# A change to a kernel

A Trainium2 kernel in raw Bass. Each change is traced through the code before it is run; then its result is given, and at the end why.

## The inputs

From the reference program:

~~~python
D_MODEL = 1024
BATCH = 1
SEQ = 1024
DEPTH = 2
SC_GROUPS = 8
SC_GROUP_DIM = 64
SC_WIDTH = SC_GROUPS * SC_GROUP_DIM
CONV_WIDTH = 3
ATT_HEADS = 8
HEAD_DIM = 64
IDX_HEADS = 4
IDX_DIM = 64
TOPK_MAX = 256
Q_BLOCK = 128
ROT_DIM = HEAD_DIM // 4
ROPE_THETA = 500000.0
IDX_SCALE = (IDX_HEADS * IDX_DIM) ** -0.5
ATT_SCALE = HEAD_DIM ** -0.5
SG_GROUPS = 8
SG_GROUP_DIM = 64
SG_WIDTH = SG_GROUPS * SG_GROUP_DIM
SG_CHUNK = 128
GLA_HEADS = 4
GLA_DK = 64
GLA_DV = 128
GLA_RANK = 16
GLA_CHUNK = 64
GATE_NORMALIZER = 16.0
D_FF = 2816
EPS = 1e-6
LN_EPS = 1e-5
N_EVEN = (DEPTH + 1) // 2
N_ODD = DEPTH // 2
EVEN_SIZES = (3 * SC_WIDTH, ATT_HEADS * HEAD_DIM, HEAD_DIM, HEAD_DIM, IDX_HEADS * IDX_DIM, IDX_DIM, IDX_HEADS)
EVEN_COLS = int(sum(EVEN_SIZES))
EVEN_SPLIT = tuple(int(c) for c in np.cumsum(EVEN_SIZES)[:-1])
EVEN_MIX = SC_WIDTH + ATT_HEADS * HEAD_DIM
ODD_COLS = int(sum(ODD_SIZES))
ODD_SPLIT = tuple(int(c) for c in np.cumsum(ODD_SIZES)[:-1])
def setup_inputs(seed: int = 0) -> dict:
    key = jax.random.key(seed)
    ks = iter(jax.random.split(key, 32))
    def nrm(shape, scale):
        return jax.random.normal(next(ks), shape, jnp.float32) * scale
    def gain(shape):
        return 1.0 + nrm(shape, 0.1)
    x = nrm((BATCH, SEQ, D_MODEL), 1.0)
    offsets = jax.random.randint(next(ks), (BATCH, 1), 0, 1024, dtype=jnp.int32)
    positions = jnp.arange(SEQ, dtype=jnp.int32)[None, :] + offsets
    return {
        'x': x,
        'positions': positions,
        'ev_norm': gain((N_EVEN, D_MODEL)),
        'ev_w_in': nrm((N_EVEN, D_MODEL, EVEN_COLS), D_MODEL ** -0.5),
        'sc_conv_w': nrm((N_EVEN, CONV_WIDTH, SC_WIDTH), CONV_WIDTH ** -0.5),
        'q_norm': gain((N_EVEN, HEAD_DIM)),
        'k_norm': gain((N_EVEN, HEAD_DIM)),
        'ev_w_out': nrm((N_EVEN, EVEN_MIX, D_MODEL), EVEN_MIX ** -0.5),
        'od_norm': gain((N_ODD, D_MODEL)),
        'od_w_in': nrm((N_ODD, D_MODEL, ODD_COLS), D_MODEL ** -0.5),
        'sg_ln_g': gain((N_ODD, SG_WIDTH)),
        'sg_ln_b': nrm((N_ODD, SG_WIDTH), 0.1),
        'sg_w': nrm((N_ODD, SG_GROUPS, SG_CHUNK, SG_CHUNK), SG_CHUNK ** -0.5),
        'sg_b': gain((N_ODD, SG_GROUPS, SG_CHUNK)),
        'gla_w_gate': nrm((N_ODD, GLA_RANK, GLA_HEADS * GLA_DK), GLA_RANK ** -0.5),
        'gla_b_gate': nrm((N_ODD, GLA_HEADS * GLA_DK), 0.1),
        'gla_o_norm': gain((N_ODD, GLA_DV)),
        'od_w_out': nrm((N_ODD, ODD_MIX, D_MODEL), ODD_MIX ** -0.5),
        'ffn_norm': gain((DEPTH, D_MODEL)),
        'ffn_w_up': nrm((DEPTH, D_MODEL, 2 * D_FF), D_MODEL ** -0.5),
        'ffn_conv_w': nrm((DEPTH, CONV_WIDTH, 2 * D_FF), CONV_WIDTH ** -0.5),
        'ffn_conv_b': nrm((DEPTH, 2 * D_FF), 0.01),
        'ffn_w_down': nrm((DEPTH, D_FF, D_MODEL), D_FF ** -0.5),
    }
def setup_inputs(seed=0):
    import zlib
    import numpy as np
    out = dict(_drawn_inputs(seed))
    spreads = {}
    factors = {'q_norm': 5.163, 'k_norm': 4.957, 'gla_b_gate': 4.522, 'ffn_conv_b': 6.054}
    for name, (base, spread) in spreads.items():
        noise = np.random.default_rng([zlib.crc32(name.encode()), seed]).standard_normal(out[name].shape)
        drawn = base * np.exp(spread * noise) if base else spread * noise
        out[name] = __import__('jax').numpy.asarray(drawn.astype(out[name].dtype))
    for name, factor in factors.items():
        out[name] = (out[name] * factor).astype(out[name].dtype)
    return out
~~~

## The kernel

This version passes the check below. Parts that the changes do not touch are left out, as marked.

~~~python
from contextlib import ExitStack
import concourse.bass as bass
from concourse import mybir
F32 = mybir.dt.float32
F16 = mybir.dt.float16
I32 = mybir.dt.int32
U8 = mybir.dt.uint8
ALU = mybir.AluOpType
ACT = mybir.ActivationFunctionType
AX_X = mybir.AxisListType.X
P = 128
D = 1024
T = 1024
KT = D // P
NB = T // P
HALF = 512
W_SCALE = 256.0
W_UNSCALE = 1.0 / W_SCALE
# ... lines 19 to 21 left out
HEADS, HD = 8, 64
IH = 4
TOPK = 256
# ... lines 25 to 34 left out
NCH = T // GC
# ... lines 36 to 40 left out
FT = D_FF // P
TM_STEPS = 5
ROPE_STEPS = 19
CAUSAL_FILL = -3.0e38
PENALTY = 2.0 ** 100
BY_DVE = [4, 3]
ACT_GROUPS = [7, 2], [6, 5]
# ... lines 48 to 58 stand in the diff
_n = 0
for _k, _v in VEC_ROWS.items():
    VEC_AT[_k] = _n
    _n += _v
NVEC = _n
POOL_NORMS = (1, 3)
def build(nc, t, out):
    ctx = ExitStack()
    with ctx:
# ... lines 68 to 71 left out
        ps = ctx.enter_context(nc.psum_tensor("ps", [P, 8, HALF], F32))
        def pair(i):
            return ps[:, 2 * i:2 * i + 2, :].rearrange("p a b -> p (a b)")
        xT = sb("xT", [P, KT, T])
# ... lines 76 to 79 left out
        work = sb("work", [P, 4, T])
# ... lines 81 to 87 left out
        vec = sb("vec", [P, NVEC])
# ... lines 89 to 93 left out
        def view(at, shape, dt=F32):
# ... lines 95 to 97 left out
            words = n if dt == F32 or dt == I32 else n // 2
# ... lines 99 to 135 left out
        tw_raw = [stage[:, 0, 0:EV_TM], stage[:, 1, 0:EV_TM]] + [view(at, [EV_TM]) for at in TW_RAW[2:]]
        TW_BY_DVE = (0, 1, 2, 3, 4)
        TW_BY_POOL = (5, 6, 7)
        score_at = [0]
        for b in range(NB):
            score_at.append(score_at[-1] + P * (b + 1))
        score = [view(8736 + score_at[b], [P * (b + 1)]) for b in range(NB)]
# ... lines 143 to 148 stand in the diff
        o_tok = work[:, 3, 0:512]
        equal_row = work[:, 2, :]
        small = sb("small", [P, 64])
        sums = small[:, 40:56].rearrange("p (b h) -> p b h", h=HEADS)
        low2 = small[:, 36:38]
        (S_V, S_CAND, S_COUNT, S_NEG, S_TAKE, S_NEGI, S_NEAR, S_TRY, S_BACK) = range(9)
        srch = sb("srch", [P, 9, 8])
        srch_i = srch[:].bitcast(I32)
        flag_rows = att.bitcast(U8).rearrange("p a b -> p (a b)"), work[:, 0:2, :].bitcast(U8).rearrange("p a b -> p (a b)")
        sign_row = stat[:].bitcast(F16).rearrange("p a b -> p (a b)")
        flags, signs = [], []
        for _c, _b in enumerate(SEARCH):
            _at = sum(P * (x + 1) for x in SEARCH[:_c])
# ... lines 162 to 165 left out
        class Rows:
            def __init__(self, rows):
                self.rows = rows
            def __getitem__(self, at):
                _, k, cols = at
# ... lines 171 to 226 left out
        w_parts, w_split, unit_done = sem("w_parts"), sem("w_split"), sem("unit_done")
# ... lines 228 to 237 left out
        early_added, EARLY0 = rope_act, 7
# ... lines 239 to 241 left out
        top_step, mask_ready = sem("top_step"), sem("mask_ready")
        cand_ready, act_counted = sem("cand_ready"), sem("act_counted")
# ... lines 244 to 247 left out
        a_cg, a_prod, a_tap, a_step, a_f, a_hi, a_mix = (
            sem("a_cg"), sem("a_prod"), sem("a_tap"), sem("a_step"), sem("a_f"), sem("a_hi"), sem("a_mix"))
# ... lines 250 to 285 left out
        unit0, ring0 = {}, {}
# ... lines 287 to 292 left out
        for name, count, ring in order:
# ... lines 294 to 301 left out
        GROUPS = [(0, 6), (6, 6), (12, 4), (16, 6)]
# ... lines 303 to 309 left out
        DOWN_AT = {(layer, g): 10 + layer * (20 + 8 * (len(GROUPS) - 1)) + 8 * g for layer in range(2) for g in range(len(GROUPS))}
        OD_AT = DOWN_AT[0, len(GROUPS) - 1] + 10
        X_ALL = DOWN_AT[1, len(GROUPS) - 1] + 10
        ITEMS = []
# ... lines 314 to 375 left out
        def raw_of(p, u):
# ... lines 377 to 379 left out
            at = n * (ITEMS[p][2] % 2) if n <= HALF else 0
            return stage[:, u, at:at + n]
        def raw_pair(p):
# ... lines 383 to 385 left out
            at = n * (ITEMS[p][2] % 2) if n <= HALF else 0
# ... lines 387 to 399 left out
        def diag_at(p, b, hh):
            at = 2 * (NB * p + b) + hh
# ... lines 402 to 426 left out
        for b in range(NB):
            for h in range(HEADS):
                for s0 in range(0, b + 1, 4):
                    add_tile(b, h, s0, min(b + 1, s0 + 4))
                if h == OUT_AFTER and b >= 1:
# ... lines 432 to 438 stand in the diff
                dst = [m[:, 4:8, b * P:(b + 1) * P] for m in (mix_hi, mix_lo)]
            else:
                dst = [m[:, h % 2, s0 * P:s1 * P].rearrange("p (k m) -> p k m", m=P) for m in (pT_hi, pT_lo)]
            return dst, ps[:, bank, 0:(s1 - s0) * P].rearrange("p (k m) -> p k m", m=P)
        def sq_base(n):
            return 8 + 10 * (n - 1)
        def half_of(row, hf):
            return row[:, hf * HALF:(hf + 1) * HALF]
# ... lines 447 to 456 left out
        def _(sp):
# ... lines 458 to 464 left out
            at = VEC_AT
# ... lines 466 to 472 left out
            ):
                sp.dma_start(vrows[at[name]:at[name] + VEC_ROWS[name], :], src).then_inc(vec_landed, 16)
# ... lines 475 to 499 left out
            def ffn_stream(layer):
# ... lines 501 to 510 left out
                sp.wait_ge(unit_done, ring0[("ev_out", "od_out")[layer]] + 1)
# ... lines 512 to 514 left out
                sp.wait_ge(w_split, unit0[f"up{layer}"] + 2)
# ... lines 516 to 527 left out
                if layer == 0:
                    for n, (kind, i) in enumerate(WOVEN, unit0["down0c_and_tm"]):
                        row = stage[:, n % 2, :]
# ... lines 531 to 563 left out
        def _(pool):
# ... lines 565 to 577 left out
            G = nc.gpsimd
# ... lines 579 to 625 left out
            def split_ring(n, u, words, ring):
                s = u % 2
                split(n, s, stage[:, s, 0:words], w_scaled[:, 0:words], w_hi[:, s, 0:words], w_lo[:, s, 0:words], ring)
            def split_section(name, units_in_body, bodies, words=lambda u: 1024, peeled=0, after_two=None):
                for u in range(peeled):
                    r = ring0[name] + u
                    if u == 2 and after_two is not None:
                        after_two()
                    split_ring(unit0[name] + u, u, words(u), r if r >= 2 else None)
                if peeled and bodies == 1:
                    return
                with pool.Fori(0, bodies - (1 if peeled else 0)) as i:
                    for u in range(units_in_body):
                        split_ring(unit0[name] + peeled + u + i * units_in_body, u, words(u),
                                   ring0[name] + peeled + u + i * units_in_body)
# ... lines 641 to 648 left out
            def norm_lows(n, m0=0, m1=2 * KT):
                for m in range(m0, m1):
                    hf, k = divmod(m, KT)
                    if low_by_pool(n, k):
                        pool.wait_ge(hhi_ready, 16 * n + m + 1)
                        cols = slice(hf * HALF, (hf + 1) * HALF)
# ... lines 655 to 705 left out
            def split_woven(down_words):
                for n, (kind, i) in enumerate(WOVEN, unit0["down0c_and_tm"]):
# ... lines 708 to 724 left out
                    else:
                        words = down_words if kind == "down" else KT * P
# ... lines 727 to 730 left out
            def ffn_split(layer):
# ... lines 732 to 757 left out
                for m in range(KT):
                    split_ring(unit0["down1c"] + m, m, nf * P, ring0["down1c"] + m)
# ... lines 760 to 766 left out
                nc.gpsimd.tensor_tensor(tw_lo[:, k, :], w_scaled[:, 0:EV_TM], tw_hi[:, k, :], ALU.subtract).then_inc(tw_split_pool, 1)
            pool.wait_ge(gain_landed, 32)
            nc.gpsimd.tensor_copy(qk_gain[:, 0:HEADS * HD].rearrange("p (h d) -> p h d", d=HD),
                                  qk_raw[:, 0:HD].unsqueeze(1).broadcast_to([P, HEADS, HD])).then_inc(gain_made, 1)
            nc.gpsimd.tensor_copy(qk_gain[:, HEADS * HD:], qk_raw[:, HD:2 * HD]).then_inc(gain_made, 1)
# ... lines 772 to 779 stand in the diff
                pool.wait_ge(ranked, b - 1)
                nc.gpsimd.tensor_scalar(s, s, value, -PENALTY, ALU.is_le, ALU.mult).then_inc(pick_step, 1)
                pool.wait_ge(pick_step, 2 * (b - 2) + 1)
                nc.gpsimd.tensor_tensor(s, s, capped[:, 0:L], ALU.add).then_inc(pick_step, 1)
                pool.wait_ge(pick_step, 2 * (b - 2) + 2)
                nc.gpsimd.tensor_tensor(s[:, 1:L], s[:, 1:L], capped[:, 0:L - 1], ALU.subtract).then_inc(picked, 1)
            split_section("ev_out", 2, 3, words=lambda u: (KT - EARLY_KS) * P)
            split_tail("ev_out", 6, (KT - EARLY_KS) * P)
            ffn_split(0)
            split_section("od_r_b", 2, 1, peeled=2)
            pool.wait_ge(wm_copied, 2)
            nc.gpsimd.affine_select(out=wmT, in_=wmT, compare_op=ALU.is_ge, fill=0.0, base=0,
                                    pattern=[[0, SG_GROUPS], [1, P]], channel_multiplier=-1).then_inc(wm_ready, 1)
            pool.wait_ge(odd_landed, 16 * 7)
            pool.wait_ge(w_split, unit0["od_r_b"] + 2)
# ... lines 795 to 802 left out
            for j in range(6):
# ... lines 804 to 807 left out
                if j == 2:
# ... lines 809 to 812 left out
                    pool.wait_ge(unit_done, ring0["od_out_a"])
# ... lines 814 to 821 left out
        def _(pe):
# ... lines 823 to 877 left out
            def wait_half(n, hf):
                by_dve, by_pool = h_parts(n, hf)
# ... lines 880 to 898 left out
            def three_pass(slot, nk, hi, lo, k0, out2, first, last_unit, operand_waits={}):
                for k in range(nk):
                    if k0 + k in operand_waits:
                        pe.wait_ge(*operand_waits[k0 + k])
                    wh = k_of(w_hi[:, slot, :], 8)[:, k, :]
                    wl = k_of(w_lo[:, slot, :], 8)[:, k, :]
                    for pss, (w, a) in enumerate(((wh, hi), (wh, lo), (wl, hi))):
                        for hf in range(2):
                            last = mm(out2[:, hf * HALF:(hf + 1) * HALF], w,
                                      a[:, k0 + k, hf * HALF:(hf + 1) * HALF],
                                      start=(first and k == 0 and pss == 0),
                                      stop=(last_unit and k == nk - 1 and pss == 2))
                return last
# ... lines 912 to 937 left out
            def ffn(layer):
# ... lines 939 to 972 left out
                def down():
                    f0, nf = GROUPS[-1]
                    at = DOWN_AT[layer, len(GROUPS) - 1]
                    name, p0, early = f"down{layer}c", 2 * bank_set(f0 + nf - 2), 10 - nf
                    def part(m, k0, k1):
# ... lines 978 to 1063 left out
            def odd():
# ... lines 1065 to 1183 left out
                def half_unit(piece):
                    j, part = divmod(piece, 2)
# ... lines 1186 to 1329 left out
            for b in range(2):
                for k in range(KT):
                    if b == 0:
                        if k in TW_BY_DVE:
                            pe.wait_ge(tw_split_dve, TW_BY_DVE.index(k) + 1)
                        else:
                            pe.wait_ge(tw_split_pool, TW_BY_POOL.index(k) + 1)
# ... lines 1337 to 1366 left out
            for n in range(12):
                pe.wait_ge((a_cg, a_prod, a_f)[n % 3], 1)
                if n >= 4:
                    i0, g0 = divmod(n - 4, 3)
                    pe.wait_ge((a_cg, a_prod, a_f)[g0], i0 + (2, 2, 3)[g0])
                pe.wait_ge(w_split, unit0["ev_sc"] + n + 1)
                three_pass(n % 2, 8, h_hi, h_lo, 0, pair(n % 4), True, True).then_inc(unit_done, 1)
            pe.wait_ge(a_mix, EARLY_KS)
# ... lines 1375 to 1390 stand in the diff
                    for rows in (k_hh, k_ll):
                        last = mm(dst[:, c:min(L, c + HALF)], q_st[:, h, b * P:(b + 1) * P],
                                  rows[:, c:min(L, c + HALF)], start=(rows is k_hh), stop=(rows is k_ll))
                last.then_inc(s_done, 1)
            def turn(b, h):
                if h is None:
                    pe.wait_ge(o_ready, b + 1)
                else:
                    pe.wait_ge(exp_done, HEADS * b + h + 1)
# ... lines 1400 to 1407 left out
            def weigh(n):
                b, h = divmod(n, HEADS)
# ... lines 1410 to 1414 left out
                        last = mm(ps[:, 6, h * HD:(h + 1) * HD], p_[:, h % 2, s * P:(s + 1) * P], v_[:, s, :],
                                  start=(s == 0 and pss == 0), stop=(s == b and pss == 2))
                last.then_inc(pv_done, 1)
            for m in range(EARLY_ALONE):
                early_unit(m)
# ... lines 1420 to 1431 stand in the diff
                if h == OUT_AFTER and b >= 1:
                    turn(b - 1, None)
                if n >= 2:
                    weigh(n - 2)
            weigh(HEADS * NB - 2)
            weigh(HEADS * NB - 1)
            turn(NB - 1, None)
            pe.wait_ge(a_mix, 4)
            with pe.Fori(0, 3) as i:
                for mi in range(2):
                    pe.wait_ge(x_added, i * 2 + (EV_AT + 1 + mi))
                    pe.wait_ge(w_split, i * 2 + (unit0["ev_out"] + 1 + mi))
                    three_pass(mi, KT - EARLY_KS, mix_hi, mix_lo, EARLY_KS, pair(mi), True, True,
                               {4: (p_lo, len(tiles))} if mi == 0 else {}).then_inc(unit_done, 1)
# ... lines 1446 to 1452 left out
        def _(act):
# ... lines 1454 to 1460 left out
            def square_tokens(b):
# ... lines 1462 to 1464 left out
                A(work[:, b % 2, :], x_tok[:, b, :], ACT.Square, accum_out=rms8[:, b:b + 1]).then_inc(sq_ready, 1)
                act.wait_ge(sq_ready, b + 1)
                A(rms8[:, b:b + 1], rms8[:, b:b + 1], ACT.Sqrt, bias=eps[:, 0:1], scale=1.0 / D).then_inc(tok_rms, 1)
            def su_scale(layer, p):
                q = su_of(layer, p)
                act.wait_ge(su_landed, X0 + 32 * (q + 1))
                A(raw_pair(p), raw_pair(p), ACT.Copy, scale=W_SCALE).then_inc(su_scaled, 1)
# ... lines 1472 to 1477 left out
            def first_raw_high(layer, u):
                q = su_of(layer, FIRST)
                act.wait_ge(su_scaled, X0 + q + 1)
                act.wait_ge(unit_done, ring0[f"up{layer}"])
# ... lines 1482 to 1488 left out
            def su_hi_raw(layer, p):
# ... lines 1490 to 1493 left out
                if p < 2:
                    act.wait_ge(unit_done, ring0[f"plain{layer}"] + 2 * p + 2)
# ... lines 1496 to 1506 left out
            def tw_high(k):
                act.wait_ge(x_landed[k], 32)
                A(tw_hi[:, k, :], tw_raw[k], ACT.Copy, scale=W_SCALE).then_inc(tw_hi_made, 1)
# ... lines 1510 to 1513 left out
            def first_high(m):
                hf, k = divmod(m, KT)
                act.wait_ge(hf_ready, m + 1)
                A(h_hi[:, k, hf * HALF:(hf + 1) * HALF], ps[:, 4 + m % 4, :], ACT.Copy,
                  scale=vec[:, VEC_AT["ev_norm"] + k:VEC_AT["ev_norm"] + k + 1]).then_inc(hhi_ready, 1)
# ... lines 1519 to 1544 left out
            def square_half(n, base, hf, mi):
                act.wait_ge(x_added, 2 + base + 7 + 2 * hf + mi)
                act.wait_ge(sq_added, sq_base(n) + 5 + mi)
                A(half_of(work[:, mi, :], hf), half_of(xT[:, 6 + mi, :], hf), ACT.Square).then_inc(sq_ready, 1)
            def root(n, hf):
                act.wait_ge(ssq_summed, 2 * (n - 1) + hf + 1)
                A(rms8[:, 4 * hf:4 * hf + 4], ps[:, 6, 4 * hf:4 * hf + 4], ACT.Sqrt, bias=eps[:, 0:1], scale=1.0 / D).then_inc(rms_ready, 1)
# ... lines 1552 to 1567 left out
            def tm_copy(b):
# ... lines 1569 to 1577 left out
                A(tm[:, b % 2, :], src[:, 0:EV_TM], ACT.Copy, scale=W_UNSCALE).then_inc(tm_copied, 1)
            def tm_rms(b):
                act.wait_ge(tm_step, TM_STEPS * b + 1)
                A(rms9[:, b % 2, 0:9], small[:, 16 * (b % 2):16 * (b % 2) + 9], ACT.Sqrt, bias=eps[:, 0:1],
                  scale=1.0 / HD).then_inc(rms9_ready, 1)
# ... lines 1583 to 1619 left out
            relu(NB - 2, 1, 2, 3)
            relu(NB - 1, 0, 1, 2, 3)
            A(small[:, 60:61], eps[:, 0:1], ACT.Copy).then_inc(a_cg, 1)
            def mixer_gate(i):
                act.wait_ge(unit_done, ring0["ev_sc"] + 3 * i + 1)
# ... lines 1625 to 1657 stand in the diff
                for tile in head_tiles[b, h]:
                    (hi, lo), turned = turned_parts(tile)
                    act.wait_ge(p_turned, tile + 1)
                    A(hi, turned, ACT.Copy).then_inc(p_hi, 1)
            for n in range(HEADS * NB + 1):
                b, h = divmod(n, HEADS)
                if n < HEADS * NB:
                    act.wait_ge(masked_max, n + 1)
                    A(att[:, h % 2, 0:P * (b + 1)], att[:, h % 2, 0:P * (b + 1)], ACT.Exp, bias=low2[:, h % 2:h % 2 + 1], scale=-1.0,
                      accum_out=sums[:, b % 2, h:h + 1]).then_inc(exp_done, 1)
                if n >= 1:
                    b, h = divmod(n - 1, HEADS)
# ... lines 1670 to 1679 left out
            def ffn(layer):
                norm(1 + 2 * layer, (EV_AT, OD_AT)[layer])
                c0 = FT * layer
                def top_high(n, op):
                    act.wait_ge(t_made, X0 + 5 * layer + n)
                    act.wait_ge(su_read, X0 + su_of(layer, FIRST) + 1)
                    at = (8, 0, 12, 4)[op]
                    hi = top_hi[:, op] if op < 3 else b_of(h_hi, 0, 1)
                    A(hi, plain_h[:, at:at + 4, :], ACT.Copy).then_inc(t_hi, 1)
                def tap2(f, g):
                    s = bank_set(f)
                    if f < 3:
                        act.wait_ge(unit_done, ring0[f"up{layer}"] + 2 * f + g + 1)
# ... lines 1693 to 1703 left out
                    A(work[:, 2 * s + g, :], pair(2 * s + g), ACT.Identity, bias=fvec[:, layer, f + (6 + g) * FT:f + (6 + g) * FT + 1],
                      scale=fvec[:, layer, f + (4 + g) * FT:f + (4 + g) * FT + 1]).then_inc(tap2_done, 1)
# ... lines 1706 to 1711 left out
                def keep(row, half, src):
                    A(work[:, row, half * HALF:(half + 1) * HALF], src, ACT.Copy).then_inc(kept, 1)
# ... lines 1714 to 1735 left out
                def late_high(f):
                    act.wait_ge(prod_done, 7 * (cross_of(layer, ITEMS.index(("up", f + 1)) - 1) + 1))
# ... lines 1738 to 1790 left out
            def odd():
# ... lines 1792 to 1800 left out
                def tm(b, par, b1):
                    act.wait_ge(otm_done, b1)
                    after_register_wait()
                    A(vv[:, bass.ds(b, 1), :].rearrange("p a c -> p (a c)"), ps[:, 2 * par, :], ACT.Gelu, scale=W_UNSCALE,
                      accum_out=vstat[:, 0, bass.ds(b, 1)]).then_inc(otm_gelu, 1)
                    A(gv[:, bass.ds(b, 1), :].rearrange("p a c -> p (a c)"), ps[:, 2 * par + 1, :], ACT.Copy,
                      scale=W_UNSCALE).then_inc(otm_copied, 1)
# ... lines 1808 to 1810 left out
                    A(work[:, par, 0:SG], vv[:, bass.ds(b, 1), :].rearrange("p a c -> p (a c)"), ACT.Square,
                      accum_out=vstat[:, 2, bass.ds(b, 1)]).then_inc(otm_sq, 1)
# ... lines 1813 to 1819 left out
                G = 1.0 / GATE_NORM
# ... lines 1821 to 1829 left out
                def gate_exps(p):
# ... lines 1831 to 1834 left out
                    A(chunk_decay[:, p, :], cum[p].rearrange("p (n c) -> p n c", c=GC)[:, :, GC - 1], ACT.Exp,
                      scale=G).then_inc(decay_ready, 1)
# ... lines 1837 to 1907 left out
                def square_out(h):
                    act.wait_ge(go_done, h + 1)
                    src = pair(HEAD_PAIR[h])
                    for b in range(NB):
                        last = A(stat[:, h % 2, b * P:(b + 1) * P], src[:, b * P:(b + 1) * P], ACT.Square,
                                 accum_out=gla_rms[:, h, b:b + 1])
# ... lines 1914 to 1945 left out
        def _(dve):
# ... lines 1947 to 1981 left out
            def first_low(m):
                hf, k = divmod(m, KT)
                cols = slice(hf * HALF, (hf + 1) * HALF)
# ... lines 1985 to 2016 left out
            def norm(n, gain, name, pairs):
# ... lines 2018 to 2023 left out
                def low(m):
                    hf, k = divmod(m, KT)
                    if not low_by_pool(n, k):
                        dve.wait_ge(hhi_ready, 16 * n + m + 1)
                        cols = slice(hf * HALF, (hf + 1) * HALF)
                        V.tensor_tensor(h_lo[:, k, cols], h_f32(n, m), h_hi[:, k, cols], ALU.subtract).then_inc(h_ready, 1)
                def slot_free(m):
                    by_dve, by_pool = h_parts(n, m // KT)
# ... lines 2032 to 2036 left out
                at = 2 if n == 2 else 3
# ... lines 2038 to 2095 left out
            def tm_rotate(b):
                cur = tm[:, b % 2, :]
                at = [TM_STEPS * b + 1]
                def st(ins):
                    ins.then_inc(tm_step, 1)
                    at[0] = at[0] + 1
                    dve.wait_ge(tm_step, at[0])
# ... lines 2103 to 2134 left out
            def add_index(b, *heads):
                L = P * (b + 1)
                for h in heads:
# ... lines 2138 to 2142 left out
                    else:
                        dve.wait_ge(idx_added, n)
                        V.scalar_tensor_tensor(out=score[b][:], in0=relu_buf[:, n % 2, 0:L], scalar=iw_tok[:, b, h:h + 1],
                                               in1=score[b][:], op0=ALU.mult, op1=ALU.add).then_inc(idx_added, 1)
# ... lines 2147 to 2164 left out
            V.memset(small[:, 58:59], 0.0).then_inc(a_f, 2)
            V.memset(small[:, 61:62], 0.0).then_inc(a_prod, 1)
            steps[0] = 0
            def ts_(ins):
                ins.then_inc(top_step, 1)
                steps[0] += 1
                dve.wait_ge(top_step, steps[0])
            def all_causal(b):
                L = P * (b + 1)
                if b:
                    ts_(V.memset(score[b][:, 0:L - P], 0.0))
                ts_(V.tensor_scalar(score[b][:, L - P:L], causal_add[:], -PENALTY / CAUSAL_FILL, None, ALU.mult))
# ... lines 2177 to 2182 stand in the diff
            def step_(ins):
                ins.then_inc(top_step, 1)
                steps[0] += 1
                return steps[0]
            def search_begin():
                V.memset(srch[:, S_V, 0:NS], 0.0)
                for b in SEARCH:
# ... lines 2190 to 2195 stand in the diff
                ts_(V.tensor_scalar(srch[:, S_NEG, 0:NS], srch[:, S_COUNT, 0:NS], float(TOPK), None, ALU.is_lt))
                V.memset(srch[:, S_BACK, 0:ND], TOPK - 0.5)
                for c, b in enumerate(BY_ACT, ND):
                    V.memset(srch[:, S_BACK, c:c + 1], float(2 * TOPK - 1 - P * (b + 1)))
                ts_(V.tensor_copy(srch_i[:, S_NEGI, 0:NS], srch[:, S_NEG, 0:NS]))
# ... lines 2201 to 2210 stand in the diff
                                       op1=ALU.bitwise_xor).then_inc(cand_ready, 1)
            def search_bit(bit, between):
                dve.wait_ge(cand_ready, 2 * bit + 1)
                shift = SEARCH_BITS - 2 - bit
# ... lines 2215 to 2225 stand in the diff
                dve.wait_ge(act_counted, 2 * bit + 2)
                dve.wait_ge(top_step, counted)
                took = step_(take(late_cols))
                dve.wait_ge(top_step, took)
                next_candidates(bit, late_cols)
            def resolve_limits():
                v, near, tr_, back = (srch_i[:, r, allc] for r in (S_V, S_NEAR, S_TRY, S_BACK))
                neg = srch_i[:, S_NEG, allc]
                dve.wait_ge(cand_ready, 2 * SEARCH_BITS + 1)
                ts_(V.tensor_scalar(v, srch_i[:, S_CAND, allc], 0, None, ALU.bitwise_xor))
                ts_(V.tensor_scalar(srch_i[:, S_V, acols], srch_i[:, S_V, acols], SIGN_BIT, None, ALU.bitwise_xor))
                ts_(V.tensor_scalar(near, v, 0xFF800000 - 2 ** 32, None, ALU.bitwise_and))
                ts_(V.scalar_tensor_tensor(out=srch[:, S_NEAR, allc], in0=srch[:, S_NEAR, allc], scalar=2.0 ** -23,
                                           in1=srch[:, S_V, allc], op0=ALU.mult, op1=ALU.add))
                V.tensor_copy(srch[:, S_TRY, allc], srch[:, S_NEAR, allc])
                ts_(V.tensor_copy(srch[:, S_BACK, allc], srch[:, S_V, allc]))
                V.copy_predicated(tr_, neg, v)
                ts_(V.copy_predicated(back, neg, near))
            def count_part(row, part, op=ALU.is_ge):
                for c in range(3 * part, 3 * part + 3):
                    ins = count(row, SEARCH[c], c, op, last=1)
                if part:
                    ts_(ins)
                else:
                    step_(ins)
            def resolve_take():
                ts_(V.tensor_scalar(srch[:, S_TAKE, allc], srch[:, S_COUNT, allc], TOPK - 0.5, None, ALU.is_ge))
                ts_(V.copy_predicated(srch_i[:, S_BACK, allc], srch_i[:, S_TAKE, allc], srch_i[:, S_TRY, allc]))
            def resolve_room():
                ts_(V.tensor_scalar(srch[:, S_COUNT, allc], srch[:, S_COUNT, allc], -PENALTY, TOPK * PENALTY, ALU.mult,
                                    ALU.add))
            def rank(b):
                c, L = SEARCH.index(b), P * (b + 1)
                if b >= 4:
                    dve.wait_ge(picked, b - 3)
                ts_(V.tensor_scalar(equal_row[:, 0:L], score[b], srch[:, S_BACK, c:c + 1], PENALTY, ALU.is_equal, ALU.mult))
                V.tensor_tensor_scan(work[:, b % 2, 0:L], equal_row[:, 0:L], srch[:, S_COUNT, c:c + 1].broadcast_to([P, L]),
                                     0.0, ALU.add, ALU.min).then_inc(ranked, 1)
                dve.wait_ge(ranked, b - 1)
            def mixer_prod(i):
                dve.wait_ge(unit_done, ring0["ev_sc"] + 3 * i + 2)
                dve.wait_ge(a_cg, i + 2)
                if i >= 1:
# ... lines 2269 to 2284 stand in the diff
                V.scalar_tensor_tensor(out=work[:, 1, :], in0=pair((3 * i + 2) % 4), scalar=W_UNSCALE, in1=work[:, 2, :],
                                       op0=ALU.mult, op1=ALU.mult).then_inc(a_f, 1)
            def mixer_low(i):
                dve.wait_ge(a_hi, i + 1)
# ... lines 2289 to 2303 stand in the diff
                    dve.wait_ge(p_hi, tile + 1)
                    V.tensor_tensor(lo, turned, hi, ALU.subtract).then_inc(p_lo, 1)
            def output(b):
                dve.wait_ge(exp_done, HEADS * (b + 1))
                V.reciprocal(sums[:, b % 2, :], sums[:, b % 2, :]).then_inc(mask_ready, 1)
                dve.wait_ge(mask_ready, b + 1)
                dve.wait_ge(pv_done, HEADS * (b + 1))
                V.tensor_tensor(o_tok[:].rearrange("p (h d) -> p h d", d=HD), ps[:, 6, :].rearrange("p (h d) -> p h d", d=HD),
                                sums[:, b % 2, :].unsqueeze(2).broadcast_to([P, HEADS, HD]), ALU.mult).then_inc(o_ready, 1)
            def attend(n0, n1):
                for n in range(n0, n1):
                    b, h = divmod(n, HEADS)
                    if n < HEADS * NB:
                        L = P * (b + 1)
                        dve.wait_ge(s_done, n + 1)
                        if h == 0 and b >= 2:
                            dve.wait_ge(picked, b - 1)
                        if n >= 2:
                            dve.wait_ge(p_turned, head_tiles[divmod(n - 2, HEADS)][-1] + 1)
                        V.tensor_tensor_reduce(att[:, h % 2, 0:L], score_banks(b, h)[:, 0:L], score[b][:], -ATT_SCALE,
                                               -CAUSAL_FILL, ALU.add, ALU.min, low2[:, h % 2:h % 2 + 1]).then_inc(masked_max, 1)
                    if n >= 2:
                        b1, h1 = divmod(n - 2, HEADS)
                        evict(b1, h1)
                        if h1 == OUT_AFTER and b1 >= 1:
                            evict(b1 - 1, None)
                    if h == 2 and b >= 1:
                        output(b - 1)
                    if h == 3 and 1 <= b <= NB - 3:
                        rank(b + 2)
            all_causal(0)
            all_causal(1)
# ... lines 2336 to 2358 stand in the diff
            dve.wait_ge(early_added, EARLY0 + KT)
            def residual(name, n, pair0=0, step=1):
                def add_tile(m, mi):
                    dve.wait_ge(unit_done, m + (ring0[name] + 1))
                    V.scalar_tensor_tensor(out=xT[:, m, :], in0=pair(pair0 + step * mi), scalar=W_UNSCALE, in1=xT[:, m, :],
                                           op0=ALU.mult, op1=ALU.add).then_inc(x_added, 1)
                with dve.Fori(0, 3) as i:
# ... lines 2366 to 2369 left out
            dve.wait_ge(pv_done, HEADS * NB)
# ... lines 2371 to 2373 left out
            def ffn(layer):
# ... lines 2375 to 2377 left out
                by_dve, by_pool = h_parts(1 + 2 * layer, 1)
                dve.wait_ge(h_ready, by_dve)
# ... lines 2380 to 2386 left out
                def cross(p, step):
# ... lines 2388 to 2396 left out
                    V.tensor_tensor(out_, a, b, ALU.add).then_inc(cross_step, 1)
                def conv(f, taps=None):
                    for g in taps or ((0, 1) if f < 3 else (1, 0)):
# ... lines 2400 to 2402 left out
                        for j in (1, 0):
                            t0, tap = 2 - j, f + (2 * j + g) * FT
                            V.scalar_tensor_tensor(out=acc[:, t0:], in0=y[:, 0:T - t0], scalar=fvec[:, layer, tap:tap + 1],
                                                   in1=acc[:, t0:], op0=ALU.mult,
                                                   op1=ALU.add).then_inc(conv_step if j else conv_done, 1)
# ... lines 2408 to 2414 left out
                def low(f, op, src, last=False, two=False):
                    dve.wait_ge(hid_hi_done, hid_high_at[layer, f, op])
                    if two:
                        ins = V.tensor_tensor(hid_two(f, 1, op), src, hid_two(f, 0, op), ALU.subtract)
                    else:
                        ins = V.tensor_tensor(hid_block(f, 1, op), src, hid_block(f, 0, op), ALU.subtract)
                    if last:
                        ins.then_inc(hid_done, 1)
                    elif f % 2 and op in (B21, T2):
                        ins.then_inc(low_made, 1)
# ... lines 2425 to 2438 left out
                def chain_end(f):
                    at = 4 * bank_set(f)
# ... lines 2441 to 2528 left out
            def odd():
                last_pair = 2 * bank_set(FT - 2)
                norm(2, VEC_AT["od_norm"], "down0c", (last_pair, last_pair + 1))
                def tm(b, par, b1):
                    row = vv[:, bass.ds(b, 1), :].rearrange("p a c -> p (a c)")
# ... lines 2534 to 2589 left out
                def take(n):
                    lv, p = divmod(n, 2)
                    size = GC >> lv
                    dve.wait_ge(lv_done, n + 1)
                    dve.wait_ge(attn_diag, p + 1)
                    if n:
                        dve.wait_ge(lv_taken, n)
                    V.copy_predicated(attn[:, 2 * p:2 * p + 2].rearrange("p h b (n c) -> p (h b) n c", c=size)[:, :, :, size // 2:],
                                      late_half(level_mask[:, lv + 1, :], lv).unsqueeze(1).broadcast_to([P, 2 * NB, P // size, size // 2]),
                                      ps[:, 4 * p:4 * p + 2, :].rearrange("p a (b n c) -> p (a b) n c", b=NB,
                                                                          c=size // 2)).then_inc(lv_taken, 1)
# ... lines 2601 to 2741 left out
~~~

## The check

Each version is built for the chip and then run in the instruction-level simulator with its race detector on. The run must end, and the outputs must be finite and agree with the reference within bounds. A version can fail by a data race, a semaphore race, a deadlock, NaN or inf, wrong values, a read of memory that it has not written, or a refusal by the build. The simulator fills memory that was never written with NaN and refuses most reads of bytes that still belong to an earlier tile.

## Change 1, to the kernel above

~~~diff
--- before.py
+++ after.py
@@ -48,11 +48,15 @@
 BY_ACT = ACT_GROUPS[1] + ACT_GROUPS[0]
 SEARCH = BY_DVE + BY_ACT
 SEARCH_BITS = 31
-MIX_EVERY, MIX_GATE, MIX_PROD, MIX_TAPS, MIX_SECOND, MIX_LOW = 7, 2, 4, 6, 7, 8
+MIX_EVERY, MIX_PROD, MIX_NEAR_TAP, MIX_FAR_TAP, MIX_SECOND, MIX_LOW = 8, 4, 5, 6, 7, 9
+MIX_GATE_BITS = (1, 10, 18, 26)
+VECTOR_MIX_BITS = [at + MIX_EVERY * i for at in (MIX_PROD, MIX_NEAR_TAP, MIX_FAR_TAP, MIX_SECOND, MIX_LOW) for i in range(4)]
+SHARED = 2
+SHARED_BY_DVE = [bit for bit in range(SEARCH_BITS) if bit not in VECTOR_MIX_BITS]
 SIGN_BIT = -2 ** 31
 EARLY_KS = 3
-EARLY_BIT = 27
 EARLY_ALONE = 4
+EARLY_HEADS = {2: 4, 8: 5, 14: 6, 20: 7}
 OUT_AFTER = 4
 VEC_ROWS = {"ev_norm": 8, "od_norm": 8, "ffn_norm": 16, "sc_conv": 12, "gate_b": 2, "o_norm": 1}
 VEC_AT = {}
@@ -143,6 +147,7 @@
         mix_hi = view(13344, [KT, T], F16)
         mix_lo = view(17440, [KT, T], F16)
         att = view(21536, [2, T])
+        score_negated = att[:, 1, 512:512 + P * (SHARED + 1)]
         pT_hi = stat[:, 0, :].bitcast(F16).rearrange("p (a b) -> p a b", a=2)
         pT_lo = stat[:, 1, :].bitcast(F16).rearrange("p (a b) -> p a b", a=2)
         relu_buf = stat
@@ -432,7 +437,9 @@
                     add_tile(b - 1, None, 0, 4)
         add_tile(NB - 1, None, 0, 4)
         def score_banks(b, h):
-            return ps[:, 2 + h % 2, :] if b < 2 else pair(h % 2)
+            return ps[:, 2 + h % 2, :] if b < 4 else pair(h % 2)
+        def early_pair(m):
+            return pair(m % 2 if m < EARLY_ALONE else 0)
         def turned_parts(tile):
             b, h, bank, s0, s1 = tiles[tile]
             if h is None:
@@ -772,8 +779,26 @@
             pool.sem_inc(w_parts, 16 - 2 * len(TW_BY_POOL))
             pool.wait_ge(tw_split_pool, len(TW_BY_POOL))
             pool.sem_inc(w_split, len(TW_BY_POOL))
-            split_section("ev_sc", 6, 2, peeled=6)
-            split_section("ev_out_a", 2, 4, words=lambda u: EARLY_KS * P)
+            def mixer_tap(i):
+                pool.wait_ge(a_prod, i + 2)
+                nc.gpsimd.tensor_scalar(work[:, 2, :], work[:, 1, :], vec[:, VEC_AT["sc_conv"] + 8 + i:VEC_AT["sc_conv"] + 9 + i], None,
+                                        ALU.mult).then_inc(a_tap, 1)
+            def mixer_high(i):
+                pool.wait_ge(a_f, i + 3)
+                nc.gpsimd.tensor_scalar(mix_hi[:, i, :], work[:, 1, :], 1.0, 1.0, ALU.mult, ALU.mult).then_inc(a_hi, 1)
+            for u in range(12):
+                split_ring(unit0["ev_sc"] + u, u, 1024, ring0["ev_sc"] + u if u >= 2 else None)
+                if u >= 3 and u % 3 == 0:
+                    mixer_tap(u // 3 - 1)
+                if u >= 3 and u % 3 == 1:
+                    mixer_high(u // 3 - 1)
+            split_ring(unit0["ev_out_a"], 0, EARLY_KS * P, ring0["ev_out_a"])
+            mixer_tap(3)
+            split_ring(unit0["ev_out_a"] + 1, 1, EARLY_KS * P, ring0["ev_out_a"] + 1)
+            mixer_high(3)
+            with pool.Fori(0, 3) as i:
+                for u in range(2):
+                    split_ring(unit0["ev_out_a"] + 2 + u + i * 2, u, EARLY_KS * P, ring0["ev_out_a"] + 2 + u + i * 2)
             for b in range(2, NB):
                 c, L = SEARCH.index(b), P * (b + 1)
                 s, value, capped = score[b], srch[:, S_BACK, c:c + 1], work[:, b % 2, :]
@@ -1375,16 +1400,18 @@
             def early_unit(m):
                 if m == 0:
                     pe.wait_ge(a_f, 5)
+                elif m == 1:
+                    pe.wait_ge(a_cg, 5)
                 else:
-                    pe.wait_ge(early_added, EARLY0 + m)
+                    pe.wait_ge(early_added, EARLY0 + (m - 1 if m < EARLY_ALONE else m))
                 pe.wait_ge(w_split, unit0["ev_out_a"] + m + 1)
-                three_pass(m % 2, EARLY_KS, mix_hi, mix_lo, 0, pair(0), True, True).then_inc(unit_done, 1)
+                three_pass(m % 2, EARLY_KS, mix_hi, mix_lo, 0, early_pair(m), True, True).then_inc(unit_done, 1)
             def scores(n):
                 b, h = divmod(n, HEADS)
                 L = P * (b + 1)
                 if n >= 2:
                     pe.wait_ge(masked_max, n - 1)
-                if n == 2 * HEADS:
+                if n == 4 * HEADS:
                     pe.wait_ge(early_added, EARLY0 + KT)
                 dst = score_banks(b, h)
                 for c in range(0, L, HALF):
@@ -1420,12 +1447,13 @@
             pe.wait_ge(a_cg, 5)
             pe.wait_ge(a_prod, 5)
             pe.wait_ge(a_f, 6)
+            pe.wait_ge(early_added, EARLY0 + EARLY_ALONE)
             scores(0)
             scores(1)
             for n in range(HEADS * NB):
                 b, h = divmod(n, HEADS)
-                if n % 2 == 0 and n // 2 < KT - EARLY_ALONE:
-                    early_unit(EARLY_ALONE + n // 2)
+                if n in EARLY_HEADS:
+                    early_unit(EARLY_HEADS[n])
                 if n + 2 < HEADS * NB:
                     scores(n + 2)
                 turn(b, h)
@@ -1625,33 +1653,22 @@
                 if i >= 1:
                     act.wait_ge(a_prod, i + 1)
                 A(work[:, 0, :], pair(3 * i % 4), ACT.Copy, scale=W_UNSCALE).then_inc(a_cg, 1)
-            def mixer_tap(i):
-                act.wait_ge(a_prod, i + 2)
-                A(work[:, 2, :], work[:, 1, :], ACT.Copy,
-                  scale=vec[:, VEC_AT["sc_conv"] + 8 + i:VEC_AT["sc_conv"] + 9 + i]).then_inc(a_tap, 1)
-            def mixer_high(i):
-                act.wait_ge(a_f, i + 3)
-                A(mix_hi[:, i, :], work[:, 1, :], ACT.Copy).then_inc(a_hi, 1)
             def sign_count(b):
                 c = SEARCH.index(b)
                 return A(signs[c - len(BY_DVE)], score[b][:], ACT.Sign, bias=srch[:, S_CAND, c:c + 1],
                          accum_out=srch[:, S_COUNT, c:c + 1])
-            def mixer_part(bit, at, operation):
-                i, r = divmod(bit - at, MIX_EVERY)
-                if r == 0 and 0 <= i < 4:
-                    operation(i)
             for bit in range(SEARCH_BITS):
                 act.wait_ge(cand_ready, 2 * bit if bit else 1)
                 for b in ACT_GROUPS[0]:
-                    last = sign_count(b)
+                    if b != SHARED or bit not in SHARED_BY_DVE:
+                        last = sign_count(b)
                 last.then_inc(act_counted, 1)
                 act.wait_ge(cand_ready, 2 * bit + 1)
                 for b in ACT_GROUPS[1]:
                     last = sign_count(b)
                 last.then_inc(act_counted, 1)
-                mixer_part(bit, MIX_SECOND, mixer_high)
-                mixer_part(bit, MIX_GATE, mixer_gate)
-                mixer_part(bit, MIX_PROD, mixer_tap)
+                if bit in MIX_GATE_BITS:
+                    mixer_gate(MIX_GATE_BITS.index(bit))
             def evict(b, h):
                 if h is not None and HEADS * b + h >= 2:
                     act.wait_ge(pv_done, HEADS * b + h - 1)
@@ -2177,6 +2194,7 @@
             ND = len(BY_DVE)
             NS = len(SEARCH)
             acols, allc = slice(ND, NS), slice(0, NS)
+            shared = SEARCH.index(SHARED)
             def count(row, b, c, op=ALU.is_ge, last=0):
                 return V.tensor_scalar(flags[SEARCH.index(b)][last], score[b][:], srch[:, row, c:c + 1], None, op,
                                        ALU.add, accum_out=srch[:, S_COUNT, c:c + 1])
@@ -2190,6 +2208,7 @@
                     L = P * (b + 1)
                     ins = V.tensor_tensor(score[b][:, L - P:L], score[b][:, L - P:L], causal_add[:], ALU.add)
                 ts_(ins)
+                V.tensor_scalar(score_negated, score[SHARED][:], -1.0, None, ALU.mult)
                 for c, b in enumerate(SEARCH):
                     ins = count(S_V, b, c)
                 ts_(ins)
@@ -2201,10 +2220,16 @@
                 ts_(V.tensor_scalar(srch_i[:, S_NEGI, acols], srch_i[:, S_NEGI, acols], 1, None, ALU.bitwise_xor))
                 ts_(V.tensor_scalar(srch_i[:, S_V, 0:NS], srch_i[:, S_NEGI, 0:NS], 31, None, ALU.logical_shift_left))
                 V.tensor_scalar(srch_i[:, S_CAND, allc], srch_i[:, S_V, allc], 1 << 30, None, ALU.bitwise_or).then_inc(cand_ready, 1)
+                dve.wait_ge(cand_ready, 1)
+                ts_(V.tensor_copy(srch[:, S_V, allc], srch[:, S_BACK, allc]))
+                ts_(V.memset(srch[:, S_V, shared:shared + 1], TOPK - 0.5))
                 ts_(V.tensor_scalar(srch_i[:, S_TRY, allc], srch[:, S_NEG, allc], -2.0, 3.0, ALU.mult, ALU.add))
             early_cols, late_cols = slice(ND + len(ACT_GROUPS[1]), NS), slice(0, ND + len(ACT_GROUPS[1]))
-            def take(cols):
-                return V.tensor_tensor(srch_i[:, S_TAKE, cols], srch[:, S_COUNT, cols], srch[:, S_BACK, cols], ALU.is_ge)
+            def take(cols, back=S_BACK):
+                return V.tensor_tensor(srch_i[:, S_TAKE, cols], srch[:, S_COUNT, cols], srch[:, back, cols], ALU.is_ge)
+            def count_shared():
+                return V.tensor_scalar(flags[shared][0], score_negated, srch[:, S_CAND, shared:shared + 1], None, ALU.is_le,
+                                       ALU.add, accum_out=srch[:, S_COUNT, shared:shared + 1])
             def next_candidates(bit, cols):
                 V.scalar_tensor_tensor(out=srch_i[:, S_CAND, cols], in0=srch_i[:, S_TAKE, cols], scalar=SEARCH_BITS - 1 - bit,
                                        in1=srch_i[:, S_NEAR, cols], op0=ALU.logical_shift_left,
@@ -2215,11 +2240,16 @@
                 op = ALU.logical_shift_left if shift >= 0 else ALU.logical_shift_right
                 step_(V.scalar_tensor_tensor(out=srch_i[:, S_NEAR, allc], in0=srch_i[:, S_TRY, allc], scalar=abs(shift),
                                              in1=srch_i[:, S_CAND, allc], op0=op, op1=ALU.bitwise_xor))
+                by_dve = bit in SHARED_BY_DVE
+                if by_dve:
+                    counted_shared = step_(count_shared())
                 for c, b in enumerate(BY_DVE):
                     last = count(S_CAND, b, c)
                 counted = step_(last)
                 dve.wait_ge(act_counted, 2 * bit + 1)
-                took = step_(take(early_cols))
+                if by_dve:
+                    dve.wait_ge(top_step, counted_shared)
+                took = step_(take(early_cols, S_V if by_dve else S_BACK))
                 dve.wait_ge(top_step, took)
                 next_candidates(bit, early_cols)
                 between()
@@ -2269,16 +2299,14 @@
                     dve.wait_ge(a_mix, i)
                 V.scalar_tensor_tensor(out=work[:, 1, :], in0=pair((3 * i + 1) % 4), scalar=W_UNSCALE, in1=work[:, 0, :],
                                        op0=ALU.mult, op1=ALU.mult).then_inc(a_prod, 1)
-            def mixer_taps(i):
-                tap = VEC_AT["sc_conv"]
-                dve.wait_ge(a_tap, i + 1)
-                for j in (1, 0):
-                    s = 2 - j
-                    V.scalar_tensor_tensor(out=work[:, 2, s:], in0=work[:, 1, 0:T - s],
-                                           scalar=vec[:, tap + 4 * j + i:tap + 4 * j + i + 1], in1=work[:, 2, s:],
-                                           op0=ALU.mult, op1=ALU.add).then_inc(a_step, 1)
-                    if j:
-                        dve.wait_ge(a_step, 2 * i + s)
+            def mixer_tap(i, j):
+                tap, s = VEC_AT["sc_conv"], 2 - j
+                if j:
+                    dve.wait_ge(a_tap, i + 1)
+                else:
+                    dve.wait_ge(a_step, 2 * i + 1)
+                V.scalar_tensor_tensor(out=work[:, 2, s:], in0=work[:, 1, 0:T - s], scalar=vec[:, tap + 4 * j + i:tap + 4 * j + i + 1],
+                                       in1=work[:, 2, s:], op0=ALU.mult, op1=ALU.add).then_inc(a_step, 1)
             def mixer_second(i):
                 dve.wait_ge(a_step, 2 * i + 2)
                 dve.wait_ge(unit_done, ring0["ev_sc"] + 3 * i + 3)
@@ -2289,15 +2317,14 @@
                 V.tensor_tensor(mix_lo[:, i, :], work[:, 1, :], mix_hi[:, i, :], ALU.subtract).then_inc(a_mix, 1)
             def add_early(m):
                 dve.wait_ge(unit_done, ring0["ev_out_a"] + m + 1)
-                V.scalar_tensor_tensor(out=xT[:, m, :], in0=pair(0), scalar=W_UNSCALE, in1=xT[:, m, :],
+                V.scalar_tensor_tensor(out=xT[:, m, :], in0=early_pair(m), scalar=W_UNSCALE, in1=xT[:, m, :],
                                        op0=ALU.mult, op1=ALU.add).then_inc(early_added, 1)
             def mixer_part(bit):
-                for at, operation in ((MIX_PROD, mixer_prod), (MIX_TAPS, mixer_taps), (MIX_SECOND, mixer_second), (MIX_LOW, mixer_low)):
+                for at, operation in ((MIX_PROD, mixer_prod), (MIX_NEAR_TAP, lambda i: mixer_tap(i, 1)),
+                                      (MIX_FAR_TAP, lambda i: mixer_tap(i, 0)), (MIX_SECOND, mixer_second), (MIX_LOW, mixer_low)):
                     i, r = divmod(bit - at, MIX_EVERY)
                     if r == 0 and 0 <= i < 4:
                         operation(i)
-                if 0 <= bit - EARLY_BIT < EARLY_ALONE:
-                    add_early(bit - EARLY_BIT)
             def evict(b, h):
                 for tile in head_tiles[b, h]:
                     (hi, lo), turned = turned_parts(tile)
@@ -2336,23 +2363,31 @@
             search_begin()
             for bit in range(SEARCH_BITS):
                 search_bit(bit, lambda: mixer_part(bit))
+            mixer_second(3)
             resolve_limits()
-            attend(0, 2)
-            add_early(4)
+            add_early(0)
             count_part(S_TRY, 0)
-            attend(2, 4)
-            add_early(5)
+            add_early(1)
             count_part(S_TRY, 1)
             resolve_take()
-            attend(4, 6)
-            add_early(6)
+            add_early(2)
+            add_early(3)
+            attend(0, 2)
+            mixer_low(3)
             count_part(S_BACK, 0, ALU.is_gt)
-            attend(6, 8)
-            add_early(7)
+            attend(2, 4)
+            add_early(4)
             count_part(S_BACK, 1, ALU.is_gt)
             resolve_room()
+            attend(4, 6)
             rank(2)
-            attend(8, HEADS * NB + 2)
+            attend(6, 10)
+            add_early(5)
+            attend(10, 16)
+            add_early(6)
+            attend(16, 22)
+            add_early(7)
+            attend(22, HEADS * NB + 2)
             V.memset(small[:, 59:60], 0.0).then_inc(x_added, 2)
             output(NB - 1)
             evict(NB - 1, None)
~~~

### Trace

1. Hunks in order.
 (a) Constants: MIX_EVERY 8, new tap, gate and head tables, SHARED = 2, SHARED_BY_DVE.
 (b) `score_negated`, words 512 to 895 of att row 1.
 (c) `score_banks` uses banks 2 and 3 for b < 4; `early_pair`.
 (d) Pool: ev_sc and ev_out_a splits unrolled, with mixer_tap and mixer_high moved there (work rows 1 and 2, mix_hi, a_tap, a_hi).
 (e) PE: waits of early_unit and scores, wait on early_added before scores(0), EARLY_HEADS.
 (f) ACT: tap and high removed, block 2 sometimes not counted, MIX_GATE_BITS.
 (g) DVE: shared column, negation, S_V as second limit row, count_shared, take with a `back` row.
 (h) DVE: taps split in two, add_early through early_pair, mixer_part table.
 (i) DVE main sequence: mixer_second(3) after the search, mixer_low(3) after both S_TRY counts, early adds and attends regrouped.

2. Bits. PROD falls at 4, 12, 20, 28; NEAR at 5, 13, 21, 29; FAR at 6, 14, 22, 30; SECOND at 7, 15, 23 and 31; LOW at 9, 17, 25 and 33. The search has bits 0 to 30, so second(3) and low(3) need explicit calls; both exist in (i). Gates run at 1, 10, 18, 26. Every operation gets i = 0 to 3 once.

3. Is the shared count right? SEARCH = [4, 3, 6, 5, 7, 2], so shared = 5, inside early_cols 4:6. ACT computes Sign(score + cand), so cand holds the negated limit, and `score_negated <= cand` is score >= limit. The limit TOPK - 0.5 is in S_V column 5. Signs need 2·pos + zeros >= 511, which differs from the plain count only at an exact tie; the search then ends at the tied value or one step below, and the S_TRY count settles that. S_V is rewritten in resolve_limits from S_CAND before it is read as a value. Semantics hold.

4. Ordering of S_COUNT column 5. A DVE count is followed by `dve.wait_ge(top_step, counted_shared)`, then take, then the cand_ready increment that ACT awaits at 2*bit. An ACT count is awaited through act_counted 2*bit+1. S_V is overwritten after `dve.wait_ge(cand_ready, 1)`. No unordered pair here. `last` on ACT in a shared bit is block 7, so the increment still exists.

5. Pool deadlock? After split u=3, tap(0) awaits a_prod 2: prod(0) needs units 0 and 1 and gate(0), all available. After u=4, high(0) awaits a_f 3: second(0) needs unit 2, split earlier. After u=6, tap(1) needs prod(1): unit 4, gate(1) at bit 10 and a_mix 1 from low(0) at bit 9, which needs high(0), already issued. PE n=6 needs a_f 3, reached at bit 7. Last trip: tap(3) follows the first ev_out_a split, whose slot waits on earlier units; prod(3) at bit 28 needs unit 10, already split. high(3) needs a_f 6 from second(3), after bit 30; nothing before that waits on it. No cycle.

6. PSUM. early_unit(0) takes pair 0 after a_f 5 (second(2) read unit 8, pair 0). early_unit(1) takes pair 1 after a_cg 5 (gate 3 read unit 9, pair 1). Units 2 and 3 wait for the adds two earlier: `m - 1` gives early_added EARLY0+1 and +2. scores(0) in bank 2 waits for EARLY0+4. Later early units use banks 0 and 1 only, while scores for b < 4 have L <= 512 and stay in banks 2 and 3; scores(32) waits for EARLY0+8. early_unit(5) at n=8 needs add_early(4), issued after attend(2,4); early_unit(7) at n=20 needs add_early(6) after attend(10,16). These are reachable.

7. att. Flags row 0 uses bytes `_at` = sum of P*(x+1). For block 2, _at = 128·(5+4+7+6+8) = 3840 and its length is 384, giving bytes 3840 to 4223, words 960 to 1055 of att. score_negated begins at word 1024+512 = 1536. They are disjoint. attend(0,2), which overwrites att, comes after the last shared count.

8. work rows under the second flag row. `flag_rows` second element is `work[:, 0:2, :].bitcast(U8)`, and count_part passes `last=1`, hence `flags[SEARCH.index(b)][1]`. The append in lines 162 to 165 is left out, but the printed `_at`, the total of 33·128 = 4224 bytes and the choice of two rows of 4096 bytes fix the layout closely. Part 0 covers blocks 4, 3, 6: bytes 0 to 2047, row 0. Part 1 covers blocks 5, 7, 2: bytes 2048 to 4223, so block 2 writes bytes 4096 to 4223, which are work[:, 1, 0:32].

9. Who still needs work[:, 1, 0:32] then? second(3) writes row 1 with a_f 6 just before resolve_limits. Pool's `mixer_high(3)` reads `work[:, 1, :]` after `pool.wait_ge(a_f, i + 3)`, and DVE's `mixer_low(3)` reads `work[:, 1, :]`, called only after attend(0,2). Between second(3) and `count_part(S_TRY, 1)` the DVE issues resolve_limits, add_early(0), count part 0 and add_early(1). Does any wait there imply high(3) is done? add_early(1) awaits early_unit(1), which needs a_cg 5 and w_split unit0+2. Pool issues the split of unit0+1 and only then mixer_high(3), so that w_split value precedes high(3). The a_hi wait sits in mixer_low, later. early_unit(2), whose split follows high(3), is awaited by add_early(2), also later. So the Pool read and the DVE write of the same 32 words are unordered.

10. The same overwrite in DVE program order also damages values: mixer_low(3) subtracts mix_hi from row 1 whose first 32 words are flag bytes. In the earlier version low(3) ran at bit 8+21 = 29, before any count_part, and high(3) preceded it, so row 1 was free then.

11. Other new operands. Pool's tensor_scalar uses SBUF only (work, vec, mix_hi); PSUM is not touched. tap(1) rewrites work row 2 after a_prod 3, issued after second(0) read it and also after its a_f wait by low(0). The far tap awaits a_step 2i+1, the second a_step 2i+2. rank(2) after resolve_room uses work rows 0 and 2; row 2's last reader second(3) is done on the same engine behind waits.

12. Weighing. The search arithmetic, PSUM pairs and Pool order close. What remains is the S_TRY part 1 count writing work[:, 1, 0:32] while Pool's mixer_high(3) may still read it, with a certain value fault for mixer_low(3) behind it. The race detector would meet the unordered pair first. The residual doubt is the unseen flag layout. The forecast is a data race.

Verdict before the run: it fails with a data race (chance of passing: 13 in 100).

### Result

The version failed with a data race.

~~~text
RaceCondition: Single-core race (core 0)
WRITE(work) without proper synchronization with prior op READ(work) which is Pool instruction #105, but this WRITE is only synchronized with Pool instructions through #104.
Prior Instruction I-961 :  PL TensorScalarPtr wait:S[a_f]>=6 out=[dt.float16@arena_set+34880:[[52288, 128], [1, 1024]]] in=[dt.float32@work_set+1024:[[4096, 128], [1, 1024]], 1, 1] op0=AluOpType.mult reverse0=False op1=AluOpType.mult reverse1=False apply_transpose=False is_tensor_scalar_addr=False is_scalar_tensor_tensor=False is_tensor_tensor_scan=False negate_second_output=False  update:S[a_hi]++1
Current Instruction I-18607 : DVE TensorScalarPtr out=[dt.uint8@work_set+3840:[[16384, 128], [1, 384]], dt.float32@srch_set+21:[[72, 128], [1, 1]]] in=[dt.float32@arena_set+11680:[[26144, 128], [1, 384]], dt.float32@srch_set+61:[[72, 128], [1, 1]]] op0=AluOpType.is_ge reverse0=False op1=AluOpType.add reverse1=False apply_transpose=False is_tensor_scalar_addr=False is_scalar_tensor_tensor=False is_tensor_tensor_scan=False negate_second_output=False  update:S[top_step]++1
~~~

## Trying a fix

Step 9 found this fault: Pool #105, reading `work_set+1024` after `a_f` 6, is `mixer_high(3)`; DVE I-18607, writing 384 bytes from byte 3840, is block 2's count in `count_part(S_TRY, 1)`. `mixer_low(3)` must precede it, supplying the `a_hi` wait and also curing step 10.

~~~diff
--- before.py
+++ after.py
@@ -2369,4 +2369,5 @@
             count_part(S_TRY, 0)
             add_early(1)
+            mixer_low(3)
             count_part(S_TRY, 1)
             resolve_take()
@@ -2374,5 +2375,4 @@
             add_early(3)
             attend(0, 2)
-            mixer_low(3)
             count_part(S_BACK, 0, ALU.is_gt)
             attend(2, 4)
~~~

`mixer_low(3)` awaits `a_hi` 4, so Pool's read is over before the count writes row 1, and its own read also comes first. Part 0 stays in row 0. No deadlock: `mixer_high(3)` needs `a_f` 6 from `mixer_second(3)` and an `ev_out_a` slot freed by an ev_sc unit, not an early add. No wait total changes. The remaining risk is a second fault behind the first, in the regrouped attends or ranks. Chance of passing: 84 in 100.

The patched version failed with a data race.

~~~text
RaceCondition: Single-core race (core 0)
WRITE(work) without proper synchronization with prior op READ(work) which is DVE instruction #531, but this WRITE is only synchronized with DVE instructions through #525.
Prior Instruction I-18606 : DVE TensorTensor wait:S[a_hi]>=4 out=[dt.float16@arena_set+43072:[[52288, 128], [1, 1024]]] in=[dt.float32@work_set+1024:[[4096, 128], [1, 1024]], dt.float16@arena_set+34880:[[52288, 128], [1, 1024]]] op=AluOpType.subtract  update:S[a_mix]++1
[cut]
~~~

### A second try, on top of the first

The first try's cause was right, but its patch fell short: the pair with Pool is gone, and the moved read now lacks an order. I-18606 is `mixer_low(3)`, DVE #531: it awaits `a_hi` 4, reads `work_set+1024`, row 1, and increments `a_mix`. The current instruction is cut; it is likely block 2's count, whose bytes 4096 to 4223 lie in that row. DVE is waited for only through #525, the last operation of `resolve_limits`; after it come `add_early(0)`, three counts, `add_early(1)` and the read, which makes 531. Issue order on DVE does not satisfy the detector here. Part 1 of the count has to wait for the read to complete, which is `a_mix` 1 from the memory seed of no other kind: the fourth of its increments, `a_mix` 4.

~~~diff
--- before.py
+++ after.py
@@ -2370,4 +2370,5 @@
             add_early(1)
             mixer_low(3)
+            dve.wait_ge(a_mix, 4)
             count_part(S_TRY, 1)
             resolve_take()
~~~

Only `mixer_low` increments `a_mix`, once for each i from 0 to 3, and PE already waits for 4, so the new wait is reachable and means that #531 has finished reading row 1. It adds no increment, so no other count shifts. `resolve_take` and `resolve_room` await the counts before ranks reuse those rows. A further missing order among the regrouped attends and ranks remains possible. Chance of passing: 85 in 100.

The patched version passed the check.

The run confirms that both orders close: `a_hi` 4 covers Pool's read, `a_mix` 4 the DVE read; the patched version was not run on a chip. It cures the fault and gives up the overlap of Pool's high part with part 1 of the S_TRY count. DVE takes its instructions in strict order, and the counts of blocks 5 and 7 come between the read and block 2's count, so the added wait on `a_mix` most likely only satisfies the detector; the order that a chip needs comes from moving `mixer_low(3)`. "`a_mix` 1 from the memory seed of no other kind" is false: `mixer_low(0)` raises it. The counts are awaited first by `ts_(ins)` in `count_part`.

## Why change 1 failed

The deciding rule, that a write must wait for another engine's read of the same bytes, comes from the message; the Trainium skill's architecture page also calls unsynchronized shared access a real hazard. The first try's run adds the second rule: the detector also wants a wait between a DVE read and a later DVE write of the same bytes.

Before the change, `mixer_low(3)` ran at bit 29 with its `a_hi` wait, and the waits of bit 30 and of `resolve_limits` on later DVE results stood between it and every `count_part`.

A chip would be harmed by the version with change 1 alone: DVE order makes its `mixer_low(3)` subtract from 32 words of flag bytes (not run).

The trace in hindsight. The forecast was right. Step 9 decided it, after step 8 placed block 2's flags across the end of work row 0. Step 8 leaned on the left-out flag layout, and the result settles that doubt.

Step 10's value fault holds by program order and was not run alone; the patched version lacks it, since `mixer_low(3)` has finished with row 1 before the block 2 count writes there.

Step 1 (d) is false in that the `ev_out_a` splits are all unrolled: only the first two are, and the other six stay in a `pool.Fori(0, 3)` loop. The forecast does not rest on it.

Step 11 is false in "after its a_f wait by low(0)": `mixer_low` waits on `a_hi`. The chain holds through `prod(1)`, which waits for `a_mix` 1; low(0) raises that after `a_hi` 1, which high(0) raises after `a_f` 3.

To carry over. When a change moves the last reader of a reused buffer later, or to another engine, list each scratch write into that buffer's bytes, short tails into the next row included. Find the wait that puts each one after that reader; this detector asks for a wait or an explicit drain even where reader and writer are both DVE instructions.
